# A change to a kernel

A Trainium2 kernel in Tile. Each change is traced through the code before it is run; then its result is given, and at the end why.

## The inputs

From the reference program:

~~~python
D_MODEL = 1024
BATCH = 1
SEQ = 512
DEPTH = 1
A_HEADS = 8
A_HEAD_DIM = 64
A_WIDTH = A_HEADS * A_HEAD_DIM
DILATED_PATTERNS = ((128, 1), (512, 4), (2048, 16))
BAND_BLOCK = 128
REL_BUCKETS = 32
REL_MAX_DIST = 2048
M_HEADS = 8
M_NOPE = 64
M_ROPE = 32
M_V = 64
M_Q_LORA = 768
M_KV_LORA = 256
M_WIDTH = M_HEADS * M_V
ROPE_THETA = 10000.0
Q_BLOCK = 128
D_FF = -(-8 * D_MODEL // (3 * 256)) * 256
N_MOD = 6
EPS = 1e-6
NEG_INF = -1e30
IN_SIZES = (3 * A_WIDTH, M_Q_LORA, M_KV_LORA, M_ROPE, D_MODEL, D_MODEL)
IN_WIDTH = 3 * A_WIDTH + M_Q_LORA + M_KV_LORA + M_ROPE + 2 * D_MODEL
IN_SPLIT_POINTS = (3 * A_WIDTH,
                   3 * A_WIDTH + M_Q_LORA,
                   3 * A_WIDTH + M_Q_LORA + M_KV_LORA,
                   3 * A_WIDTH + M_Q_LORA + M_KV_LORA + M_ROPE,
                   3 * A_WIDTH + M_Q_LORA + M_KV_LORA + M_ROPE + D_MODEL)
DEPTH_2 = 2
GRID_W = 64
CTX_LEN = 256
MIX_WIDTH = D_MODEL
FOURIER_WIDTH = MIX_WIDTH // 4
F_OFF = 0
def setup_inputs(seed=0):
    out = dict(first_inputs(seed))
    for name, value in second_inputs(seed + 1).items():
        if name != "x":
            out[name + "_2"] = value
    return out
def setup_inputs(seed=0):
    import zlib
    import numpy as np
    out = dict(_drawn_inputs(seed))
    spreads = {}
    factors = {'rel_bias': 3.728,
     'b_ada': 2.903,
     'g_mix': 8.0,
     'g_q_lora': 8.0,
     'g_kv_lora': 8.0,
     'g_ffn': 3.269,
     'ctx_2': 4.459,
     'norm1_g_2': 8.0,
     'norm2_g_2': 6.864,
     'q_norm_g_2': 8.0,
     'k_norm_g_2': 8.0}
    for name, (base, spread) in spreads.items():
        noise = np.random.default_rng([zlib.crc32(name.encode()), seed]).standard_normal(out[name].shape)
        drawn = base * np.exp(spread * noise) if base else spread * noise
        out[name] = __import__('jax').numpy.asarray(drawn.astype(out[name].dtype))
    for name, factor in factors.items():
        out[name] = (out[name] * factor).astype(out[name].dtype)
    return out
~~~

## The kernel

This version passes the check below. Parts that the changes do not touch are left out, as marked.

~~~python
import contextlib
import itertools
import math
import numpy as np
import concourse.bass as bass
import concourse.tile as tile
from concourse import bacc as _bacc
from concourse import mybir
from concourse._compat import with_exitstack
from concourse.bass_utils import run_bass_kernel_spmd
F32 = mybir.dt.float32
F32R = mybir.dt.float32r
# ... lines 13 to 17 left out
P = 128
T = 512
TC = 256
D = 1024
KD = D // P
EPS = 1e-6
NEG = -1e30
NE = 16
TWO_PI = 2.0 * math.pi
# ... lines 27 to 30 left out
def _two_pi_parts():
    parts, rest = [], TWO_PI
    for _ in range(3):
# ... lines 34 to 39 left out
def _constants():
    f4 = np.float32
    eye = np.eye(P, dtype=f4)
# ... lines 43 to 79 left out
    mult = ((dist >= 0) & (dist <= 128)).astype(int) + ((dist >= 0) & (dist % 4 == 0)) + ((dist >= 0) & (dist % 16 == 0))
# ... lines 81 to 101 left out
    inv = (f4(10000.0) ** (-np.arange(0, 64, 2, dtype=f4) / f4(64))).astype(f4)
    row, col = (t // 64).astype(f4), (t % 64).astype(f4)
    ax = np.zeros((2, P, T))
    for p in range(P):
        ang = (row if p < 64 else col) * inv[p % 32]
        ax[0, p] = np.cos(ang)
        ax[1, p] = np.sin(ang) * (-1.0 if p % 64 < 32 else 1.0)
# ... lines 109 to 118 left out
class Kern:
    def __init__(self, ctx, tc, a):
        self.ctx, self.tc, self.nc, self.a = ctx, tc, tc.nc, a
# ... lines 122 to 136 left out
    def nm(self, s):
        self.n += 1
        return f"{s}_{self.n}"
# ... lines 140 to 144 left out
    def u(self, dt=F32, pool=None):
        return (pool or self.up).tile([P, 512], dt, tag="u", name=self.nm("u"))
# ... lines 147 to 160 left out
            t = self.tmp.tile([P, T], F32, tag="tmp", name=self.nm("t"))
# ... lines 162 to 168 left out
    def mmp(self, tag="mm", shape=(P, 512)):
        return self.ps.tile(list(shape), F32, tag=tag, name=self.nm(tag))
    def copy(self, out, in_):
        self.flip ^= 1
        if self.flip:
            self.nc.scalar.copy(out, in_)
        else:
            self.nc.vector.tensor_copy(out, in_)
    def load_w(self, src, kt, cols):
        t = self.wp.tile([P, 2048], F32, tag="W", name=self.nm("W"))
# ... lines 179 to 182 left out
        wh, wl = self.sp.tile([P, 2048], F32R, tag="S", name=self.nm("wh")).rearrange("p (s k c) -> s p k c", s=2, c=P)
        for to, of, n in pieces:
# ... lines 185 to 199 left out
    def mm3(self, ps, wh, wl, x, kt, k0=0):
# ... lines 201 to 207 left out
    def split(self, ps, n, scale=None, pool=None):
# ... lines 209 to 217 left out
    def square_into(self, accs, t, i, n, scale=1.0, parts=1, alone=False):
        nc = self.nc
        if alone:
            accs.append(self.scratch(n))
            nc.scalar.activation(accs[-1], t, AF.Square, scale=scale)
        elif i < parts:
            if len(accs) <= i:
                accs.append(self.unit(n)[:, :n])
            nc.scalar.activation(accs[i], t, AF.Square, scale=scale)
        else:
            sq = self.scratch(n)
            nc.scalar.activation(sq, t, AF.Square, scale=scale)
            eng = nc.gpsimd if i % parts else nc.vector
            eng.tensor_tensor(accs[i % parts], accs[i % parts], sq, ALU.add)
    def sums(self, accs, n, ps=None):
        nc = self.nc
        if ps is None:
            ps = self.mmp("aux")[:, : n // P]
        for t in range(n // P):
            for i, acc in enumerate(accs):
                nc.tensor.matmul(ps[:, t : t + 1], acc[:, t * P : t * P + P], self.ones[:, 0:1], start=i == 0, stop=i == len(accs) - 1)
        return ps
# ... lines 240 to 247 left out
        for _ in range(3):
# ... lines 249 to 252 left out
    def rstd(self, ps, width, keep=False):
        w = ps.shape[1]
        ms = self.sm(16)[:, :w]
        out = self.const([P, w], name="inv") if keep else self.sm(16)[:, :w]
        self.nc.vector.tensor_scalar(ms, ps, 1.0 / width, EPS, ALU.mult, ALU.add)
        return self.rsqrt(ms, out)
    def spread(self, cols, n, out=None, tag="aux"):
        nc = self.nc
        ps = self.mmp(tag)[:, :n]
        for t in range(0, n // P, 2):
            dg = self.small.tile([P, 2, P], F32, tag="diag", name=self.nm("diag"), bufs=2)
            c, e = cols[:, t : t + 2], self.eye
            c = bass.AP(tensor=c.tensor, offset=c.offset, ap=[list(x) for x in c.ap] + [[0, P]])
            e = bass.AP(tensor=e.tensor, offset=e.offset, ap=[list(e.ap[0]), [0, 2], list(e.ap[1])])
            self.last = nc.vector.tensor_tensor(dg, e, c, ALU.mult).ins
            nc.tensor.matmul(ps[:, t * P : t * P + TC], self.ones, dg, start=True, stop=True)
        if out is None:
            out = self.unit(n)[:, :n]
        nc.scalar.copy(out, ps)
        return out
    def modulated(self, x, n, g, b, inv, pool=None, out=None):
# ... lines 274 to 297 left out
        ps = self.mmp("aux")
# ... lines 299 to 306 left out
        self.eye, self.flipm, self.swap, self.selr, self.cd, self.sd = (c[:, i * P : (i + 1) * P] for i in range(6))
# ... lines 308 to 310 left out
        self.ones = self.const([P, P], name="ones")
# ... lines 312 to 329 left out
        ps, qn, kn = self.transposed_rows([rows(a["pool_scale_2"]), rows(a["q_norm_g_2"]), rows(a["k_norm_g_2"])])
# ... lines 331 to 333 left out
    def gemv(self, w, vs, bias, mod, secs, wide=False):
        nc = self.nc
        for s in secs:
            if wide:
                accs = [self.ap.tile([P, D], F32, tag="acc", name=self.nm("acc")) for _ in range(2)]
            else:
                accs = [self.u()]
            for i in range(4):
                wt = self.wp.tile([P, 2, D], F32, tag="W", name=self.nm("G"))
# ... lines 343 to 348 left out
        ps = self.mmp("aux")
# ... lines 350 to 380 left out
        ps = self.mmp("aux")
# ... lines 382 to 395 left out
        for _ in range(n):
# ... lines 397 to 403 left out
        for _ in range(n):
# ... lines 405 to 433 left out
        ps = self.mmp()
# ... lines 435 to 448 left out
            t = self.wp.tile([P, 2048], F32, tag="W", name=self.nm("X"))
# ... lines 450 to 460 left out
        self.xT = [big[k // 4][:, k % 4, :] for k in range(KD)]
        return self.load_T(self.a["x"][0], T, self.xT)
    def load_ctx(self):
        t = self.cx.tile([P, KD, TC], F32, tag="ctx", name="ctxT")
# ... lines 465 to 468 left out
        pr = self.pp.tile([P, 512], F32, tag="P", name=self.nm("P"))[:, :n]
# ... lines 470 to 491 left out
    def block1(self):
# ... lines 493 to 501 left out
        ps = self.mmp("O")
# ... lines 503 to 515 left out
        accs = []
# ... lines 517 to 521 left out
        inv = self.spread(self.rstd(self.sums(accs, T, self.mmp("S")[:, :4]), D), T, tag="S")
# ... lines 523 to 527 left out
        mod = lambda s: self.mod1[:, 8 * s : 8 * s + 8]
# ... lines 529 to 544 left out
            t = self.wp.tile([P, 2048], F32, tag="W", name=self.nm("rev")).rearrange("p (h c) -> p h c", c=512)
# ... lines 546 to 607 left out
        zero = self.tmp.tile([P, T], F32, tag="tmp", name=self.nm("zero"))
# ... lines 609 to 614 left out
        st = {}
# ... lines 616 to 634 left out
        ps = self.mmp()
        self.mm3(ps, wh, wl, h, KD)
        pr = self.tmp.tile([P, 512], F32, tag="tmp", name=self.nm("pr"))
        nc.vector.tensor_tensor(pr, ps, ek, ALU.mult)
        ps = self.mmp()
        nc.tensor.matmul(ps, self.selr, pr, start=True, stop=True)
# ... lines 641 to 721 left out
        def to_x(m, ps, q=slice(0, T)):
# ... lines 723 to 734 left out
        first = [self.load_w(w[:, 0:256], KD, 256) for w in (wg, wu)]
        h = [[self.u(F32R) for _ in range(KD)] for _ in range(2)]
        for q, inv in zip(HALVES, invs):
# ... lines 738 to 750 left out
        def after(q):
# ... lines 752 to 754 left out
            ms, inv = self.sm(16)[:, :4], self.const([P, 4], name="inv")
# ... lines 756 to 761 left out
        for nt in (8, 8, 6):
# ... lines 763 to 773 left out
                    t = self.tmp.tile([P, 512], F32, tag="tmp", name=self.nm("sg"))
# ... lines 775 to 802 left out
            if f0 == 8 * P:
                C = Stream("c", TC, 1, 32, self.cT)
                accs = []
# ... lines 806 to 812 left out
        self.nc.scalar.activation(qg, ps, AF.Identity, scale=gain)
# ... lines 814 to 818 left out
        t = self.tmp.tile([P, T], F32, tag="tmp", name=self.nm("t"))[:, :n]
# ... lines 820 to 824 left out
        sq = self.tmp.tile([P, T], F32, tag="tmp", name=self.nm("sq"))[:, :n]
# ... lines 826 to 841 left out
            tab = self.wp.tile([P, 2048], F32, tag="W", name=self.nm("dft"))
# ... lines 843 to 854 left out
    def pool_diffs(self, st, i):
# ... lines 856 to 865 left out
        add = lambda o, x, lo, hi, d0, d1: nc.gpsimd.tensor_tensor(o[:, lo:hi], x[:, lo + d0 : hi + d0], x[:, lo + d1 : hi + d1], ALU.add)
# ... lines 867 to 892 left out
            pr = self.pp.tile([P, 768], F32, tag="P", name=self.nm("P"))[:, :nk]
# ... lines 894 to 912 left out
    def ctx_norm(self, layer, C):
        mod = lambda s: self.mod2[layer][:, 1, 8 * s : 8 * s + 8]
        C.h = self.modulated(C.xT, TC, self.gain(self.n1[layer], mod(1)), mod(0), self.spread(C.inv, TC), pool=self.yp)
    def front(self, layer, streams, last):
        nc, a = self.nc, self.a
        X, C = streams
        X.fine = C.fine = not last
        mod = lambda st, s: self.mod2[layer][:, st.v, 8 * s : 8 * s + 8]
        X.pool, C.pool = self.up, self.yp
        w_in = a["w_in_2"][layer]
        order = (2, 3, 4, 5, 1, 0) if last else (4, 5, 2, 3, 1, 0)
        ahead = self.first if last else self.ahead(w_in[:, 256 * order[0] :], KD)
# ... lines 925 to 928 left out
        nc.gpsimd.dma_start(wf, a["w_fourier_2"][layer].rearrange("(k p) c -> p k c", p=P))
        wpool = self.tmp.tile([P, 2, P], F32, tag="wpool", name=self.nm("wpool"), bufs=1)
        nc.gpsimd.memset(wpool, 0.0)
        for g in range(4):
            r = 64 * (g % 2)
            nc.gpsimd.dma_start(wpool[r : r + 64, g // 2, r : r + 64], a["w_pool_2"][layer, g])
        if layer == 0:
            gain = self.gain(self.n1[layer], mod(X, 1))
            g = self.const([P, 8], name="gain")
            nc.vector.tensor_tensor(g, gain, self.g_fin, ALU.mult)
            X.h = [[self.u(F32R) for _ in range(KD)] for _ in range(2)]
            for q, inv in zip(HALVES, self.inv12):
                self.modulated(part(X.xT, q), TC, g, mod(X, 0), self.spread(inv, TC), out=[part(t, q) for t in X.h])
            fin = self.u()
            for q, inv in zip(HALVES, self.inv1):
                self.spread(inv, TC, fin[:, q])
        kt = [self.kv.tile([P, 768], F32, tag="K", name=self.nm("K")) for _ in range(2)]
        vt = [self.kv.tile([P, 6, P], F32, tag="V", name=self.nm("V")) for _ in range(2)]
        act = [X] if last else [X, C]
        for st in streams:
            st.q, st.f, st.p, st.mix = [], [], [], [None] * 8
            st.ms, st.sc, st.nsc = self.sm(16), self.sm(16), self.sm(16)
        def project(i, st, ps):
            n = st.n
            nt = n // P
            k0 = 0 if st is X else T
            if 8 <= i < 10:
                sq, qg = self.head_square(ps, n), self.gained(ps, n, self.kn[layer])
                yield
                inv = self.rstd(self.sums([sq], n), P)
                kg = self.turned(qg, n) if st is X else qg
                yield
                row = self.spread(inv, n, self.tmp.tile([P, T], F32, tag="tmp", name=self.nm("row"))[:, :n])
                nc.vector.tensor_tensor(kt[i - 8][:, k0 : k0 + n], kg, row, ALU.mult)
            elif i >= 10:
                t = self.tmp.tile([P, T], F32, tag="tmp", name=self.nm("v"))[:, :n]
                self.copy(t, ps)
                yield
                tp = self.mmp("T")
                for j in range(nt):
                    nc.tensor.transpose(tp[:, j * P : j * P + P], t[:, j * P : j * P + P], self.eye)
                self.copy(vt[i - 10][:, k0 // P : (k0 + n) // P, :], tp[:, :n].rearrange("p (j q) -> p j q", q=P))
            elif i >= 4:
                hd = i - 4
                sq, qg = self.head_square(ps, n), self.gained(ps, n, self.qn[layer])
                yield
                ms = st.ms[:, hd * nt : hd * nt + nt]
                nc.vector.tensor_scalar(ms, self.sums([sq], n), 1.0 / P, EPS, ALU.mult, ALU.add)
                st.q.append(self.turned(qg, n) if st is X else qg)
                if hd == 3:
                    w = 4 * nt
                    self.rsqrt(st.ms[:, :w], st.sc[:, :w])
                    nc.vector.tensor_scalar(st.sc[:, :w], st.sc[:, :w], P**-0.5, None, ALU.mult)
                    nc.vector.tensor_scalar(st.nsc[:, :w], st.sc[:, :w], -1.0, None, ALU.mult)
            else:
                t = self.unit(n)[:, :n]
                self.copy(t, ps)
# ... lines 986 to 994 left out
        for c in order:
            first = c == order[0]
            if c == 4 and last:
                self.ctx_norm(layer, C)
            raw = None if first else self.load_w(w_in[:, c * 256 : c * 256 + 256], KD, 256)
            todo = [(o, st) for o in (0, 1) for st in (C, X) if st in act or c >= 4]
            sets = ahead if first else [None] * 2
            if c == order[0] == 4:
                todo = [(0, C), (1, C), (0, X), (1, X)]
            for o, st in todo:
                sets[o] = sets[o] or self.split_w(raw, KD, [(0, o * P, P)])
                if first and st is X:
# ... lines 1007 to 1012 left out
                else:
                    ps = self.mmp("S" if st is C else "mm", (P, 1024) if st is C else (P, 512))[:, : st.n]
# ... lines 1015 to 1019 left out
            if c == 2:
                for k in range(2):
# ... lines 1022 to 1024 left out
                    self.copy(af[:, k, :], ps)
            if c == 5 and layer == 0:
                for k in range(KD):
                    nc.vector.scalar_tensor_tensor(X.xT[k], X.xT[k], self.g_fin[:, k : k + 1], fin, ALU.mult, ALU.mult)
                self.dbg("x2", self.xT[0])
        while late:
            advance()
        def behind():
            if not last:
                for hd in range(4):
                    yield from self.attend(C, hd, kt[hd // 2], vt[hd // 2], T, TC)
            for st in act[::-1]:
                yield from self.fourier(st, st.f, af)
            for st in act[::-1]:
                yield from self.pooled(st, wpool, self.pscale[layer])
        bg = behind()
        for hd in range(4):
            for _ in self.attend(X, hd, kt[hd // 2], vt[hd // 2], 0, 768):
                next(bg, 0)
                next(bg, 0)
        for _ in bg:
            pass
        for st in act:
            self.router(layer, st)
        for st in act:
            st.mixs = ([m[0][:, : st.n] for m in st.mix], [m[1][:, : st.n] for m in st.mix])
            st.accs = []
            def to_x(m, ps, st=st):
                nc.vector.scalar_tensor_tensor(st.xT[m], ps, mod(st, 2)[:, m : m + 1], st.xT[m], ALU.mult, ALU.add)
                self.square_into(st.accs, st.xT[m], m, st.n, alone=m == 7)
                if st is C and m % 2:
                    next(toks, 0)
            self.lo = nc.vector if st is X else nc.gpsimd
            self.dense(a["w_out_2"][layer], KD, st.mixs, st.n, to_x)
            self.lo = nc.vector
            self.dbg(st.name + f"a{layer}", st.xT[0])
            if st is C:
                for _ in toks:
                    pass
                self.fetch(X, 0)
            self.route(layer, st, st is act[-1])
            if st is C:
                list(self.gather(X, True))
            elif not last:
                toks = self.tokens(st)
        if last:
# ... lines 1071 to 1073 left out
    def router(self, layer, st):
        nc, a = self.nc, self.a
        mod = lambda s: self.mod2[layer][:, st.v, 8 * s : 8 * s + 8]
        st.g, st.b = self.gain(self.n2[layer], mod(4)), mod(3)
        tw = lambda: self.unit(TC)[:, 0:TC].rearrange("p (k e) -> p k e", e=32)
        wide = lambda t: bass.AP(tensor=t.tensor, offset=t.offset, ap=[list(x) for x in t.ap] + [[0, NE]])
        wr, gw = tw(), tw()
        nc.gpsimd.dma_start(wr[:, :, 0:NE], a["w_router_2"][layer].rearrange("(k p) e -> p k e", p=P))
        nc.gpsimd.memset(gw, 0.0)
        nc.gpsimd.tensor_tensor(gw[:, :, 0:NE], wr[:, :, 0:NE], wide(st.g), ALU.mult)
        nc.gpsimd.tensor_tensor(wr[:, :, 0:NE], wr[:, :, 0:NE], wide(st.b), ALU.mult)
        ps = self.mmp("aux")
        for k in range(KD):
            nc.tensor.matmul(ps[:, 0:NE], self.ones, wr[:, k, 0:NE], start=k == 0, stop=k == KD - 1)
        bw = self.const([P, NE], name="bw")
        nc.vector.tensor_copy(bw, ps[:, 0:NE])
        gb, rows = self.const([P, 2, 8], name="gb"), self.unit(TC)
        nc.vector.tensor_copy(gb[:, 0, :], st.g)
        nc.vector.tensor_copy(gb[:, 1, :], st.b)
        ps = self.mmp("aux")
        for h in range(2):
            nc.tensor.transpose(ps[0:8, h * P : h * P + P], gb.rearrange("p v (i h) -> p (v i) h", h=2)[:, :, h], self.eye)
        nc.vector.tensor_copy(rows[0:8, 0:TC], ps[0:8, 0:TC])
        st.gb = self.const([P, 2, 8], name="gb")
        ps = self.mmp("aux")
        for j in range(2):
            nc.tensor.transpose(ps[:, 8 * j : 8 * j + 8], rows[0:8, j:TC:2], self.eye[0:8, 0:8])
        nc.vector.tensor_copy(st.gb.rearrange("p v (i j) -> p j v i", j=2), ps[:, 0:16].rearrange("p (j v i) -> p j v i", j=2, v=2))
        st.router = gw, bw
    def route(self, layer, st, toks):
# ... lines 1104 to 1106 left out
        mod = lambda s: self.mod2[layer][:, st.v, 8 * s : 8 * s + 8]
        gw, bw = st.router
        lg = self.mmp("T")[:, :n]
        for k in range(KD):
            q = k % 4
            nc.tensor.matmul(lg[32 * q : 32 * q + 32, :], gw[:, k, :], st.xT[k], start=k < 4, stop=k >= 4)
        wide = lambda t: bass.AP(tensor=t.tensor, offset=t.offset, ap=[list(x) for x in t.ap] + [[0, NE]])
        lq = self.tmp.tile([P, T], F32, tag="tmp", name=self.nm("lq"))[:, :n]
        (nc.vector.tensor_copy if st.cap == 32 else nc.scalar.copy)(lq, lg)
        st.inv = inv = self.rstd(self.sums(st.accs, n), D)
        ps = self.mmp("aux")
        for t in range(nt):
            nc.tensor.matmul(ps[:, t * NE : t * NE + NE], lq[:, t * P : t * P + P], self.sel16, start=True, stop=True)
        aff = self.rp.tile([P, 4, NE], F32, tag="aff" + st.name, name=self.nm("aff"), bufs=1)[:, :nt, :]
        for t in range(nt):
            nc.vector.scalar_tensor_tensor(aff[:, t, :], ps[:, t * NE : t * NE + NE], inv[:, t : t + 1], bw, ALU.mult, ALU.add)
# ... lines 1123 to 1126 left out
        nc.vector.tensor_reduce(sm, aff, AX.X, ALU.add)
        nc.vector.reciprocal(sm, sm)
        nc.vector.tensor_tensor(aff, aff, wide(sm), ALU.mult)
        per = P // st.cap
        st.affx = self.rp.tile([P, 4, NE // per, per + 1], F32, tag="affx" + st.name, name=self.nm("affx"), bufs=1)[:, :nt]
        tp = self.mmp("aux")
        for t in range(nt):
            nc.tensor.transpose(tp[0:NE, t * P : t * P + P], aff[:, t, :], self.eye)
        work, mask = self.unit(n)[0:NE, :n], self.unit(n)[0:NE, :n]
        for r in range(st.cap // 8):
            m8, src = self.sm(8), work if r else tp[0:NE, :n]
            nc.vector.max(m8[0:NE, :], src)
            nc.vector.match_replace(work, m8[0:NE, :], src, -1.0)
            if r == 0:
                for t in range(nt):
                    nc.gpsimd.tensor_copy(st.affx[:, t, :, 0:per], aff[:, t, :].rearrange("p (g j) -> p g j", j=per))
                    tk = self.tok[:, t : t + 1]
                    nc.gpsimd.tensor_copy(st.affx[:, t, :, per], bass.AP(tensor=tk.tensor, offset=tk.offset, ap=[list(tk.ap[0]), [0, NE // per]]))
            if r == 0 and toks:
                for _ in self.tokens(st):
                    pass
        nc.vector.tensor_scalar(mask, work, 0.0, None, ALU.is_lt)
        nc.vector.tensor_tensor_scan(work, mask, mask, 0.0, ALU.add, ALU.bypass)
        nc.vector.tensor_tensor(work, work, mask, ALU.mult)
        tp = self.mmp("aux")
        for t in range(nt):
            nc.tensor.transpose(tp[:, t * NE : t * NE + NE], work[:, t * P : t * P + P], self.eye[0:NE, 0:NE])
        st.slot = self.rp.tile([P, 4, NE], F32, tag="slot" + st.name, name=self.nm("slot"), bufs=1)[:, :nt, :]
        nc.vector.tensor_copy(st.slot, tp[:, : nt * NE].rearrange("p (t e) -> p t e", e=NE))
    def tokens(self, st):
        nc, inv = self.nc, st.inv
        st.hh, st.hl = [], []
        for t in range(st.n // P):
            tp = self.mmp("S", (P, 1024))
            for k in range(KD):
                nc.tensor.transpose(tp[:, k * P : k * P + P], st.xT[k][:, t * P : t * P + P], self.eye)
            if st.fine:
                for c in range(2):
                    o = self.u()
                    nc.scalar.activation(o, tp[:, 512 * c : 512 * c + 512], AF.Copy, scale=inv[:, t : t + 1])
# ... lines 1167 to 1169 left out
            hh, hl = ([self.u(F32R, st.pool) for _ in range(2)] for _ in range(2))
            for c in range(2):
                src = tp[:, 512 * c : 512 * c + 512]
                full = self.tmp.tile([P, T], F32, tag="tmp", name=self.nm("full"))
                nc.scalar.activation(hh[c], src, AF.Copy, scale=inv[:, t : t + 1])
                nc.scalar.activation(full, src, AF.Copy, scale=inv[:, t : t + 1])
# ... lines 1176 to 1179 left out
    def chosen(self, st, e0):
        nc = self.nc
        nt, cap = st.n // P, st.cap
        w = st.span * cap
        oh = [self.unit(2 * w, F32R)[:, : 2 * w].rearrange("p (t c) -> p t c", c=w) for _ in range(nt // 2)]
        st.oh = [oh[t // 2][:, t % 2, :] for t in range(nt)]
        for t in range(nt):
            s = st.slot[:, t, e0 : e0 + st.span]
            s = bass.AP(tensor=s.tensor, offset=s.offset, ap=[list(x) for x in s.ap] + [[0, cap]])
            io = self.iota[:, :cap]
            io = bass.AP(tensor=io.tensor, offset=io.offset, ap=[list(io.ap[0]), [0, st.span], list(io.ap[1])])
            nc.vector.tensor_tensor(st.oh[t].rearrange("p (e s) -> p e s", s=cap), s, io, ALU.is_equal)
    def picks(self, st, e0):
        nc = self.nc
        nt, cap = st.n // P, st.cap
        w, per = st.span * cap, P // cap
        st.next = [], [], [], []
        for g in range(w // P):
            ps = self.mmp("aux")[:, : per + 1]
            for t in range(nt):
                nc.tensor.matmul(ps, st.oh[t][:, g * P : g * P + P].bitcast(F32), st.affx[:, t, e0 // per + g, :], start=t == 0, stop=t == nt - 1)
            gt, ix = (self.rp.tile([P, 1], F32, tag=x + st.name, name=self.nm(x), bufs=2 * w // P) for x in ("gt", "ix"))
            it = self.rp.tile([P, 1], I32, tag="it" + st.name, name=self.nm("it"), bufs=2 * w // P)
            nc.vector.tensor_copy(it, ps[:, per : per + 1])
            nc.vector.tensor_copy(ix, ps[:, per : per + 1])
            for j in range(per):
                r = slice(j * cap, j * cap + cap)
                nc.vector.tensor_copy(gt[r, :], ps[r, j : j + 1])
                if st.fine:
                    g1 = self.rp.tile([P, 1], F32, tag="g1" + st.name, name=self.nm("g1"), bufs=2 * st.span)
                    i1 = self.rp.tile([P, 1], I32, tag="i1" + st.name, name=self.nm("i1"), bufs=2 * st.span)
                    nc.vector.tensor_copy(g1[0:cap, :], ps[r, j : j + 1])
                    nc.vector.tensor_copy(i1[0:cap, :], ps[r, per : per + 1])
                    st.next[3].append((g1[0:cap, :], i1[0:cap, :]))
            for o, x in zip(st.next, (gt, ix, it)):
                o.append(x)
    def fetch(self, st, e0):
# ... lines 1217 to 1219 left out
        st.rows = [t[:, D * g : D * g + D] for g in range(2)]
        for r, it in zip(st.rows, st.next[2]):
            self.nc.gpsimd.indirect_dma_start(r, None, self.a["tokens_" + st.name], bass.IndirectOffsetOnAxis(it, 0))
    def gather(self, st, act=False):
        nc = self.nc
        nt, w = st.n // P, st.span * st.cap
        st.xe = []
        for k in range(KD):
            ps = self.mmp()[:, :w]
            i = 0
            for g, r in enumerate(st.rows if st.fine else ()):
                c = 256 * (k // 2) + k % 2
                nc.tensor.transpose(ps[:, g * P : g * P + P], r[:, c : c + 255 : 2], self.eye)
            for t in range(0 if st.fine else nt):
                for src in (st.hh, st.hl):
                    c = 256 * (k % 4 // 2) + k % 2
                    nc.tensor.matmul(ps, src[t][k // 4][:, c : c + 255 : 2], st.oh[t], start=i == 0, stop=i == 2 * nt - 1)
                    i += 1
            if k * w % T == 0:
                row = self.u()
            x = row[:, k * w % T : k * w % T + w]
            if act or k % 2:
                nc.scalar.activation(x, ps, AF.Identity, scale=st.gb[:, 0, k : k + 1], bias=st.gb[:, 1, k : k + 1])
            else:
# ... lines 1244 to 1256 stand in the diff
                sc = self.unit(st.n, F32R)
                self.nc.vector.tensor_scalar(sc, self.row[:, : st.n], ix, None, ALU.is_equal)
            scs.append(sc)
        st.out = (scs, st.here[0])
    def load_e(self, src, i):
        pool, tag, bufs = self.places[self.turn % len(self.places)]
        self.turn += 1
# ... lines 1264 to 1276 stand in the diff
    def experts(self, layer, streams):
        nc, a = self.nc, self.a
        mod = lambda st, s, layer=layer: self.mod2[layer][:, st.v, 8 * s : 8 * s + 8]
        later = []
        self.row = self.u()
        nc.gpsimd.dma_start(self.row, a["token"])
        ws = [a[w][layer] for w in ("w_gate_2", "w_up_2", "w_down_2")]
        for e in range(NE):
            for st in streams:
                if e % st.span == 0:
                    if st.fine:
                        st.here = st.next
                    if e or st is not streams[-1]:
                        st.cur = st.xe
                if st.cap == 64 and e % 4 == 1 and e + 3 < NE:
                    if st.fine:
                        self.fetch(st, e + 3)
                    else:
                        self.chosen(st, e + 3)
# ... lines 1296 to 1304 stand in the diff
                    if not st.fine:
                        continue
                    if e == NE - P // st.cap and wi == 1:
                        back = self.summed(st, mod(st, 5))
# ... lines 1309 to 1318 stand in the diff
                wts = {}
                for i, st in steps:
                    if i not in wts:
                        wts[i] = self.load_e(ws[wi][e], i)
                    for j in range(2):
                        k = 2 * i + j
                        if wi < 2:
                            if wi == 0 and st is streams[-1] and next(ready, 0) is None:
                                st.cur = st.xe
                            lhs = st.cur[k][:, e % st.span * st.cap : (e % st.span + 1) * st.cap]
                            if st.fine:
# ... lines 1330 to 1343 stand in the diff
                        list(self.gather(st))
                    if wi == 0:
                        st.hid = self.xp.tile([P, w], F32, tag="hid" + st.name, name=self.nm("hid"), bufs=2)
                        nc.scalar.activation(st.hid, st.ps, AF.Silu)
                    elif wi == 1:
                        nc.vector.tensor_tensor(st.hid, st.ps, st.hid, ALU.mult)
                        tp = self.mmp()
                        for i in range(w // P):
                            c = 256 * (i // 2) + i % 2
                            nc.tensor.transpose(tp[:, i * P : i * P + P], st.hid[:, c : c + 255 : 2], self.eye)
                        ht = self.xp.tile([P, w], F32, tag="ht" + st.name, name=self.nm("ht"), bufs=2)
                        self.copy(ht, tp[:, :w])
                        if st.fine:
                            v = ht.rearrange("p (g b q t) -> p b q g t", b=2, q=4, t=32)
                            st.lhs = [v[:, k % 2, k // 2] for k in range(KD)]
                        else:
                            nw = w // P
                            st.lhs = [ht[:, P * (k % nw) + st.cap * (k // nw) : P * (k % nw) + st.cap * (k // nw) + st.cap] for k in range(KD)]
                    else:
                        per = P // st.cap
                        r = e % per
                        if st.fine and e < NE - per:
                            self.add_rows(st, e)
                            continue
                        if r == 0:
                            st.y32 = self.xp.tile([P, D], F32, tag="y32" + st.name, name=self.nm("y32"), bufs=2 if st.fine else 1)
                        end = layer == 0 and e == NE - 1
                        with self.tc.issue_after(self.last) if end and st.cap == 32 else contextlib.nullcontext():
                            n = 32 if st.fine else st.cap
# ... lines 1373 to 1380 stand in the diff
                                    for _ in later.pop():
                                        pass
                if wi == 1:
                    while later:
                        for _ in later.pop(0):
                            pass
    def add_rows(self, st, e):
        nc, cap = self.nc, st.cap
        gate, token = st.here[3][e % st.span]
        y = self.xp.tile([P, D], F32, tag="y32" + st.name, name=self.nm("y32"), bufs=2)
        for g in range(cap // 32):
            for s in range(4):
                self.copy(y[32 * g : 32 * g + 32, 256 * s : 256 * s + 256], st.ps[32 * s : 32 * s + 32, 256 * g : 256 * g + 256])
        nc.gpsimd.tensor_scalar(y[0:cap, :], y[0:cap, :], gate, None, ALU.mult)
        nc.gpsimd.indirect_dma_start(self.a["sums_" + st.name], bass.IndirectOffsetOnAxis(token, 0), y[0:cap, :], None, compute_op=ALU.add)
    def summed(self, st, gv):
        nc = self.nc
        rows = []
        for t in range(st.n // P):
            if t % 2 == 0:
                y = self.yp.pool.tile([P, 4 * T], F32, tag="y", name=self.nm("sums"), bufs=2)
            rows.append(y[:, D * (t % 2) : D * (t % 2) + D])
            nc.gpsimd.dma_start(rows[-1], self.a["sums_" + st.name][t * P : t * P + P, :])
        yield
        for k in range(KD):
            ps = self.mmp()[:, : st.n]
            for t, r in enumerate(rows):
                nc.tensor.transpose(ps[:, t * P : t * P + P], r[:, k * P : k * P + P], self.eye)
            nc.vector.scalar_tensor_tensor(st.xT[k], ps, gv[:, k : k + 1], st.xT[k], ALU.mult, ALU.add)
            yield
    def scatter(self, st, g, gv, norm):
        nc = self.nc
        sc, gate = st.out[0][g], st.out[1][g]
        parts = [st.y32]
        if not norm:
            yh = self.xp.tile([P, D], F32R, tag="yh" + st.name, name=self.nm("yh"), bufs=1)
            yl = self.xp.tile([P, D], F32R, tag="yl" + st.name, name=self.nm("yl"), bufs=1)
            nc.scalar.activation(yh, st.y32, AF.Identity, scale=gate)
            nc.vector.scalar_tensor_tensor(yl, st.y32, gate, yh.bitcast(F32), ALU.mult, ALU.subtract)
            parts = [yh, yl]
        yield
        for q in HALVES[: st.n // TC] if norm else (slice(0, st.n),):
            with self.tc.issue_after(self.last) if q.start else contextlib.nullcontext():
                accs = []
                for k in range(KD):
                    ps = self.mmp()[:, : q.stop - q.start]
                    for y in parts:
                        nc.tensor.matmul(ps, y[:, k * P : k * P + P], sc[:, q], start=y is parts[0], stop=y is parts[-1])
# ... lines 1429 to 1435 stand in the diff
                    if q.start == 0:
                        st.h = [[self.u(F32R) for _ in range(KD)] for _ in range(2)]
                        g1 = self.gain(self.n1[1], self.mod2[1][:, 0, 8:16])
                        row = self.spread(st.inv, TC)
# ... lines 1440 to 1456 stand in the diff
            self.nc.gpsimd.dma_start(o, t)
class Stream:
    def __init__(self, name, n, v, cap, xT):
        self.name, self.n, self.v, self.cap, self.xT = name, n, v, cap, xT
        self.fine = True
        self.span = 2 * P // cap
class Units:
    def __init__(self, pool):
        self.pool, self.left = pool, []
    def tile(self, shape, dt, tag, name):
        if not self.left:
            t = self.pool.tile([P, 4 * T], dt, tag="y", name=name, bufs=2)
            self.left = [t[:, T * i : T * i + T] for i in range(4)]
        return self.left.pop(0)
class Pools:
    def __init__(self, ctx, tc, name, bufs):
        self.bufs = bufs
        self.pools = {t: ctx.enter_context(tc.tile_pool(name=name + t, bufs=1, space=PSUM, reuse_waits="tile")) for t in bufs}
    def tile(self, shape, dt, tag, name):
        return self.pools[tag].tile(shape, dt, tag=tag, name=name, bufs=self.bufs[tag])
def program(tc, a, upto=9):
    from contextlib import ExitStack
    with ExitStack() as ctx:
# ... lines 1480 to 1483 left out
        with ExitStack() as c1:
            pools(c1, wp=("w1", 5), tmp=("t1", 3), pp=("p1", 3), up=("u1", 39), ap=("a1", 3))
            k.ps = Pools(c1, tc, "ps1", {"aux": 2, "O": 1, "T": 1, "mm": 2, "S": 2})
# ... lines 1487 to 1491 left out
        pools(ctx, wp=("w2", 3), up=("u2", 35), rp=("r2", 1))
        X, C = Stream("x", T, 0, 64, k.xT), k.C
        for layer in range(2):
            last = layer == 1
            k.half = {}
            with ExitStack() as c2:
                pools(c2, kv=("kv2", 2), pp=("p2", 2), tmp=("t2", 3))
                k.ps = Pools(c2, tc, f"ps2_{layer}", {"aux": 1, "mm": 2, "T": 1, "S": 2} if last else {"aux": 1, "T": 1, "S": 2, "mm": 2})
                k.front(layer, [X, C], last)
            k.half = {}
            with ExitStack() as c3:
                pools(c3, xp=("x2", 1), **({} if last else {"tmp": ("t3", 3)}))
                tags = {"aux": 1, "mm": 3, "ax": 2} if last else {"aux": 1, "ax": 2, "ac": 2, "mm": 3}
                k.ps = Pools(c3, tc, f"ps3_{layer}", tags)
                k.turn = 0
                k.places = ([(k.cx, "ctx", 1)] + [(k.yp.pool, "y", 2)] * 2 if last else []) + [(k.wp, "W", 3)] * 3 + [(k.sp, "S", 2)] * 2 + ([(k.xp, "W", 3)] * 3 if last else [])
# ... lines 1508 to 1515 stand in the diff
    "w_router_2 w_gate_2 w_up_2 w_down_2"
).split()
def kernel(**inputs):
    nc = _bacc.Bacc("TRN2", target_bir_lowering=False, num_devices=1, dynamic_dma_scratch_size=8192)
    arrays, aps = {}, {}
    def give(name, value):
        value = np.ascontiguousarray(value)
        arrays[f"in_{name}_dram"] = value
        aps[name] = nc.dram_tensor(f"in_{name}_dram", value.shape, mybir.dt.from_np(value.dtype), kind="ExternalInput").ap()
    for name in NAMES:
        give(name, np.asarray(inputs[name]))
    for name, value in _constants().items():
        give("const_" + name, value)
        aps[name] = aps["const_" + name]
    aps["scr"] = nc.dram_tensor("bias_scratch", (8, 640), F32, kind="Internal").ap()
    for name, n in (("x", T), ("c", TC)):
        for table in ("tokens_", "sums_"):
            aps[table + name] = nc.dram_tensor(table + name, (n, D), F32, kind="Internal").ap()
    aps["out"] = nc.dram_tensor("out_0_dram", (1, T, D), F32, kind="ExternalOutput").ap()
# ... lines 1535 to 1538 left out
~~~

## The check

Each version is built for the chip and then run in the instruction-level simulator with its race detector on. The run must end, and the outputs must be finite and agree with the reference within bounds. A version can fail by a data race, a semaphore race, a deadlock, NaN or inf, wrong values, a read of memory that it has not written, or a refusal by the build. The simulator fills memory that was never written with NaN and refuses most reads of bytes that still belong to an earlier tile. Tile gives a tile its slot at its first write; tiles of one tag take their slots in the order in which the code first writes them, while other ready work may be reordered; a deadlock over slots is found when the kernel is built.

## Change 1, to the kernel above

~~~diff
--- before.py
+++ after.py
@@ -1244,13 +1244,13 @@
                 nc.vector.tensor_scalar(x, ps, st.gb[:, 0, k : k + 1], st.gb[:, 1, k : k + 1], ALU.mult, ALU.add)
             st.xe.append(x)
             yield
-    def spreaders(self, st):
+    def spreaders(self, st, end):
         scs = []
         for ix in st.here[1]:
             if st.fine and ix is not st.here[1][-1]:
                 scs.append(None)
                 continue
-            if st.fine:
+            if end and ix is st.here[1][-1]:
                 sc = self.unit(st.n)
                 self.nc.vector.tensor_scalar(sc, self.row[:, : st.n], ix, st.here[0][-1], ALU.is_equal, ALU.mult)
             else:
@@ -1264,13 +1264,14 @@
         t = pool.tile([P, 4 * T], F32, tag=tag, name=self.nm("E"), bufs=bufs).rearrange("p (k c) -> p k c", c=D)
         self.nc.sync.dma_start(t, src[256 * i : 256 * i + 256, :].rearrange("(p k) c -> p k c", p=P))
         return t
-    def tokens_times(self, st, ps, lhs, wt, j, first, last):
+    def tokens_times(self, st, ps, lhs, wt, j, first, last, two=None):
         nc = self.nc
         if st.fine:
             for g in range(st.cap // 32):
                 for q in range(4):
-                    nc.tensor.matmul(ps[32 * q : 32 * q + 32, 256 * g : 256 * g + 256], lhs[:, g, :],
-                                     wt[:, j, 256 * q : 256 * q + 256], start=first and g == 0, stop=last, skip_group_check=True)
+                    p, c = (two, 0) if g and two is not None else (ps, 256 * g)
+                    self.product = nc.tensor.matmul(p[32 * q : 32 * q + 32, c : c + 256], lhs[:, g, :], wt[:, j, 256 * q : 256 * q + 256],
+                                                    start=first and (g == 0 or p is not ps), stop=last, skip_group_check=True).ins
         else:
             for q in range(2):
                 nc.tensor.matmul(ps[64 * q : 64 * q + 64, :], lhs, wt[:, j, 512 * q : 512 * q + 512], start=first, stop=last)
@@ -1296,9 +1297,22 @@
                         list(self.gather(st))
                 if st.fine and st.cap == 64 and e % 4 == 3 and e + 1 < NE:
                     list(self.gather(st))
+            if layer and e == NE - 2:
+                self.gv = self.xp.tile([P, D], F32, tag="gv", name=self.nm("gv"), bufs=1)
+                for c in (0, 4):
+                    self.spread(mod(streams[0], 5)[:, c : c + 4], T, self.gv[:, P * c : P * c + T])
+            if layer and e == NE - 1:
+                self.xk = []
+                for t in range(4):
+                    for c in range(2):
+                        ps = self.mmp()
+                        for k in range(4):
+                            nc.tensor.transpose(ps[:, k * P : k * P + P], self.xT[4 * c + k][:, t * P : t * P + P], self.eye)
+                        self.xk.append(self.u())
+                        self.copy(self.xk[-1], ps)
             ready = iter(()) if e else self.gather(streams[-1])
             for wi in range(3):
-                if layer == 0 and (e, wi) == (NE - 1, 1):
+                if layer == 0 and (e, wi) == (NE - 2, 2):
                     raw = self.load_w(a["w_in_2"][1][:, 512:768], KD, 256)
                     self.first = [self.split_u(raw, KD, o) for o in (0, P)]
                 for st in streams:
@@ -1309,10 +1323,12 @@
                         next(back)
                         st.back = back
                     if e == NE + 1 - P // st.cap and wi:
-                        for _ in itertools.islice(st.back, 4):
-                            pass
+                        with self.tc.issue_after(self.product):
+                            for _ in itertools.islice(st.back, 4):
+                                pass
                 for st in streams:
                     st.ps = self.mmp("a" + st.name)[:, : 512 if st.cap == 64 else 256]
+                    st.two = self.mmp("ax") if layer == 0 and (e, wi) == (NE - 1, 2) and st.cap == 64 else None
                 steps = [(i, st) for i in range(4) for st in streams]
                 if (e, wi) in ((0, 0), (NE - 1, 2)):
                     steps = [(i, st) for st in streams for i in range(4)]
@@ -1330,14 +1346,14 @@
                                 lhs = lhs.rearrange("p (g t) -> p g t", t=32)
                         else:
                             lhs = st.lhs[k]
-                        self.tokens_times(st, st.ps, lhs, wts[i], j, k == 0, k == KD - 1)
+                        self.tokens_times(st, st.ps, lhs, wts[i], j, k == 0, k == KD - 1, st.two)
                 for st in streams:
                     w = 512 if st.cap == 64 else 256
                     if wi == 1 and e % st.span == 0 and (not st.fine or e == NE - st.span):
                         if not st.fine:
                             self.picks(st, e)
                             st.here = st.next
-                        self.spreaders(st)
+                        self.spreaders(st, e == NE - st.span)
                     if wi == 1 and st.cap == 32 and e == 6:
                         self.fetch(st, e + 2)
                     if wi == 1 and st.cap == 32 and e == 7:
@@ -1373,8 +1389,19 @@
                             c = 8 * n
                             for g in range(st.cap // n):
                                 for s in range(D // c):
-                                    self.copy(st.y32[st.cap * r + n * g : st.cap * r + n * g + n, c * s : c * s + c], st.ps[n * s : n * s + n, c * g : c * g + c])
-                            if r == per - 1:
+                                    to, of = st.y32[st.cap * r + n * g : st.cap * r + n * g + n, c * s : c * s + c], st.ps[n * s : n * s + n, c * g : c * g + c]
+                                    if st.two is not None:
+                                        if g:
+                                            nc.scalar.copy(to, st.two[n * s : n * s + n, 0:c])
+                                        else:
+                                            nc.vector.tensor_copy(to, of)
+                                    elif layer and e >= NE - per:
+                                        nc.vector.tensor_tensor(to, of, self.gv[n * s : n * s + n, c * s : c * s + c], ALU.mult)
+                                    else:
+                                        self.copy(to, of)
+                            if layer and e == NE - 1:
+                                self.store(st.y32, st.out[0][-1])
+                            elif r == per - 1:
                                 later.append(self.scatter(st, e % st.span // per, mod(st, 5), end))
                                 next(later[-1])
                                 if e == NE - 1:
@@ -1429,7 +1456,7 @@
                     x = st.xT[k][:, q]
                     nc.vector.scalar_tensor_tensor(x, ps, gv[:, k : k + 1], x, ALU.mult, ALU.add)
                     if norm:
-                        self.square_into(accs, x, k, TC, parts=2, alone=k > 5)
+                        self.square_into(accs, x, k, TC, alone=True)
             if norm:
                 st.inv = self.rstd(self.sums(accs, TC), D, keep=True)
                 if st.cap == 64:
@@ -1440,17 +1467,14 @@
                     else:
                         row = self.spread(st.inv, TC)
                     self.modulated(part(st.xT, q), TC, g1, self.mod2[1][:, 0, 0:8], row, out=[part(t, q) for t in st.h])
-    def store(self):
-        nc = self.nc
-        out = self.a["out"][0]
-        for t in range(4):
-            for c in range(2):
-                ps = self.mmp()
-                for k in range(4):
-                    nc.tensor.transpose(ps[:, k * P : k * P + P], self.xT[4 * c + k][:, t * P : t * P + P], self.eye)
-                o = self.u()
-                self.copy(o, ps)
-                nc.sync.dma_start(out[t * P : t * P + P, 512 * c : 512 * c + 512], o)
+    def store(self, y, sc):
+        nc = self.nc
+        for c in range(2):
+            for t in range(4):
+                ps, x = self.mmp(), self.xk[2 * t + c]
+                nc.tensor.matmul(ps, sc[:, t * P : t * P + P], y[:, T * c : T * c + T], start=True, stop=True)
+                nc.vector.tensor_tensor(x, ps, x, ALU.add)
+                nc.sync.dma_start(self.a["out"][0][t * P : t * P + P, T * c : T * c + T], x)
     def dbg(self, name, t):
         o = self.a.get("dbg_" + name)
         if o is not None:
@@ -1508,8 +1532,6 @@
                 k.experts(layer, [X] if last else [X, C])
                 k.dbg(f"xb{layer}", k.xT[0])
                 k.dbg(f"cb{layer}", C.xT[0])
-                if last:
-                    k.store()
 NAMES = (
     "x c positions rel_bias w_ada b_ada g_mix w_in g_q_lora w_uq g_kv_lora w_ukv w_up_a w_up_b w_o g_ffn w_gate w_up w_down g_final "
     "c_2 ctx_2 c_ctx_2 ada_w_2 ada_b_2 norm1_g_2 norm2_g_2 w_in_2 w_fourier_2 w_pool_2 pool_scale_2 q_norm_g_2 k_norm_g_2 w_out_2 "
~~~

### Trace

1. The hunks, in order:
 - `spreaders(st, end)`: the gate is folded into the last one-hot only when `end`, now for non-fine streams too.
 - `tokens_times`: optional second bank `two`; `self.product` keeps the last matmul.
 - `experts`, before `wi`: `gv` (tag "gv", pool `xp`, 4 KiB per partition) at e=14, `xk` (8 `u` tiles) at e=15. Both are for layer 1.
 - The layer-0 load of `self.first` moves from (15,1) to (14,2).
 - `st.back` is advanced inside `issue_after(self.product)`; `st.two` comes from tag "ax".
 - Evacuation: `two` copies, a `gv` multiply, and `store` in place of the last `scatter`.
 - `scatter` with `norm`: `parts=2, alone=k > 5` becomes `alone=True`.
 - `store` is rewritten and its old call removed.

2. Spreaders. `X.fine = C.fine = not last`, so layer 0 is fine and layer 1 is not. `self.span = 2 * P // cap` gives X 4 and C 8. In layer 0 the call is made only at `e == NE - st.span` (X 12, C 8), so `end` is true and the old result stands. In layer 1 X calls at e=0, 4, 8, 12. Only e=12 has `end`, giving `[F32R one-hot, F32 one-hot times gate]`. The scatter at e=13 takes g = 13%4//2 = 0, the ungated one, and gates `yh` and `yl` itself. The gated one goes only to `store`. The gate is applied once on each path.

3. Is `two` started correctly? For X, cap 64, g runs 0 and 1. At (15,2) in layer 0, g=1 goes to `two[32q:32q+32, 0:256]` with `start=first and (g == 0 or p is not ps)`, true at k=0 on each quadrant. Without `two`, g=1 starts at column 256 with no start, after g=0 cleared that quadrant's bits. The Trainium skill's PSUM page says that a starting matmul clears the whole 2 KiB bank over the quadrants it writes; here the two groups have separate banks. Tag "ax" has 2 banks: `ps` and `two` fill both once the wi=1 product has been read by the multiply into `hid`, which the wi=2 operand needs anyway. Scalar reads `two`, Vector reads `ps`: different banks. Closed.

4. Does `issue_after(self.product)` form a cycle? It is reached only past `if not st.fine: continue`: C at e=13, X at e=15, with wi 1 and 2. `self.product` is then the last matmul of the preceding wi, traced earlier, and does not read what those transposes write. The edge points backwards. Closed.

5. `gv`. Two calls, c=0 and 4, fill `gv[:, 0:512]` and `gv[:, 512:1024]`, each through a ones-matmul of a diagonal, so every partition holds the same row. The first read is at e=14, wi=2: n=64, `to = y32[64r:64r+64, 512s:...]`, `of = ps[64s:...]`, gv at 64s. There is one PSUM input and one SBUF input on Vector, which is legal. All 128 rows and 1024 columns of `y32` are written by (14,2) and (15,2) before `store`. The allocation grows by 4 KiB, and the full total cannot be formed from the printed lines.

6. Does `xk` miss an update? The scatter from e=13 is appended to `later` and drained at e=14, wi=1. At the top of e=15 nothing is pending, so `xT` holds every pair up to e=13. `xk[2t+c]` holds tokens of t and columns 512c; `store` uses the same index. `sc[:, tP:tP+P]` times `y[:, 512c:512c+512]` gives [128 tokens, 512] in one bank. Vector adds it to `xk`, then DMA stores the tile. The shapes and the sum agree. The eight `u` tiles replace those of the old `store`.

7. The move of `self.first` by two phases holds its `u` tiles a little longer. `split_u` is left out; at that time the last `xe` sets are already formed and `st.h` comes later, as before. No fault shows.

8. `alone=True`. In `scatter`, q is a half of 256 columns and k runs 0..7. The printed branch: `accs.append(self.scratch(n))`, then a Square into it. Before, k=0 and 1 took `unit`, k=2..5 used a scratch that one add consumed at once, and only k=6 and 7 left scratches living until `sums`. Now eight scratches per half live until `self.sums(accs, TC)`.

9. How many slots back `scratch`? Its body is left out. The printed line in that span is `t = self.tmp.tile([P, T], F32, tag="tmp", ...)`, and `k.half = {}` is reset each time the `tmp` pool changes, which fits 256-column halves cut from a `tmp` tile. In layer 0 this phase opens `"tmp": ("t3", 3)`; by the pattern of `wp=("w2", 3)` beside `(k.wp, "W", 3)`, that is three slots. Packed in pairs, eight halves are four tiles; unpacked they are eight. Both exceed three.

10. Can an early tile be freed in time? `sums` runs t outer, i inner: t=0 reads accs 0..7, then t=1 reads accs 0..7. Tile 1 (accs 0 and 1) is released only after the matmuls t=1, i=0 and i=1. These follow t=0, i=6 on TensorE, in the same `ps` bank. Matmul t=0, i=6 needs the square of k=6, which first writes the fourth tile. That write waits for tile 1's release. So: square 6 waits for a slot, the slot waits for matmul (1,0), matmul (1,0) stands behind (0,6), and (0,6) waits for square 6.

11. Could reordering open the ring? Matmul (1,0) would have to pass (0,6). Both write one bank and (1,0) has `start`, so that order would clear column 0's accumulation bits. The language keeps same-bank TensorE writes in queue order, so the ring closes. Before the change only one or two scratch tiles had to live until the sums, which fits three slots.

12. Weighing. The second bank, the `gv` multiply, the gated one-hot and the rewritten store close on printed lines. The slot ring in the layer-0 scatter is the first and strongest fault and would be met while scheduling at build time. It rests on `scratch` drawing from the three-slot `tmp` pool, whose body is not printed. The forecast is a deadlock over slots.

Verdict before the run: it deadlocks (chance of passing: 36 in 100).

### Result

The version deadlocked.

~~~text
DeadlockException: Deadlock detected!
Tile E_3135_18560 (needed by I-18561, InstDMACopy from kernel.py::1265) is waiting for a slot of tag 'ctx' of pool 'ctx' (bufs=1); all of that tag's slots are held by ctxT_891.
Tile t_2659_16439 (needed by I-16440, InstActivation from kernel.py::222) is waiting for a slot of tag 'tmp' of pool 't3' (bufs=3); all of that tag's slots are held by t_2650_16412, t_2653_16421, t_2656_16430.
Tile wh_2782_16989 (needed by I-16990, InstTensorCopy from kernel.py::186) is waiting for a slot of tag 'S' of pool 'split' (bufs=2); all of that tag's slots are held by wh_2751_16856, wh_2758_16900.
Tile mm_2692_16536 (needed by I-16537, InstMatmult from kernel.py::1455) is waiting for a slot of tag 'mm' of pool 'ps3_0mm' (bufs=3); all of that tag's slots are held by mm_2687_16522, mm_2689_16527, mm_2690_16531.
Tile W_2859_17439 (needed by I-17440, InstDMACopy from kernel.py::180) is waiting for a slot of tag 'W' of pool 'w2' (bufs=3); all of that tag's slots are held by W_2781_16987, W_2817_17181, W_2843_17343.
If the tiles on a line above must be live at the same time, raise bufs= for their tag or give some of them another tag.
  line 1557, in kernel: with tile.TileContext(nc) as tc:
~~~

## Trying a fix

Steps 8 to 10 found this. The second line of the message is theirs: t_2659 waits at line 222 for tag 'tmp' of t3, whose three slots hold t_2650, t_2653 and t_2656. Eight paired halves need four tiles; `alone=True` set it off. At most three may stay live.

~~~diff
--- before.py
+++ after.py
@@ -1457,5 +1457,5 @@
                     nc.vector.scalar_tensor_tensor(x, ps, gv[:, k : k + 1], x, ALU.mult, ALU.add)
                     if norm:
-                        self.square_into(accs, x, k, TC, alone=True)
+                        self.square_into(accs, x, k, TC, parts=2, alone=k > 1)
             if norm:
                 st.inv = self.rstd(self.sums(accs, TC), D, keep=True)
~~~

Squares 0 and 1 return to the two `unit` halves used before the change; squares 2 to 7 stay alone and need three paired `tmp` tiles, exactly the three slots. No add returns. The spare is zero, so an odd half left over before a scatter would need a fourth tile; the names in the message suggest even pairing. Hidden risks are the earlier `self.first`, the eight `xk` tiles and the space for `gv`. Chance of passing: 77 in 100.

The patched version passed the check.

The pass confirms that six standing squares fit the three slots and that nothing behind the deadlock stopped the build or the run; nothing was run on a chip. The patch cures the fault for the check and adds no order. It gives up `alone=True` for squares 0 and 1, which sit in `unit` as before. That the pairing is even was inferred from tile names, since the body of `scratch` is left out. The other hunks passed only together.

## Why change 1 failed

The rule is that of the tag's slots: when all of a tag's slots are held, and the last reader of each holder must stay behind a write that waits for one of those slots, none of them can ever be freed. Here `sums` runs t outside i, so every square of the half is still needed when the last one is written. Before the change, k=0 and 1 sat in `unit`, k=2 to 5 were each consumed by an add, and only 6 and 7 lived on as scratches. The message's other waits are likely knock-on.

On a chip. The build stops while the instructions are being ordered, so no program exists and nothing reaches a chip.

The trace in hindsight. Steps 8 to 10 decided it, and they hold. Step 9 rested on the left-out body of `scratch`; the message settles the tag, the pool and its three slots, and the tile names fit the pairing. Step 11, on TensorE writes to one bank keeping their order, remains likely, since the message does not print that link. Step 7 leaned on the left-out `split_u` and step 5 on a space total that could not be formed; the patched version keeps both edits, and it builds and passes. The trace named no second fault.

To carry over. When a change replaces running accumulators with one scratch tile per term that is read only after the loop, count the tiles live at that read against the tag's bufs, and check whether the loop order of the reads can free the first tile before the last is written.
